# A change to a kernel

A Trainium2 kernel in raw Bass. Each change is traced through the code before it is run; then its result is given, and at the end why.

## The inputs

From the reference program:

~~~python
D_MODEL = 1024
BATCH = 1
SEQ = 512
DEPTH = 2
GRID_W = 64
CTX_LEN = 256
N_MIXERS = 3
HEAD_DIM = 64
ROPE_BASE = 10000.0
ROPE_PAIRS_PER_AXIS = HEAD_DIM // 4
Q_BLOCK = 128
NORM_EPS = 1e-6
NEG_INF = -1e30
DIFF_HEADS = D_MODEL // (2 * HEAD_DIM)
NA_HEADS = D_MODEL // HEAD_DIM
NA_KH_MAX = 8
NA_KW = 16
SWA_HEADS = D_MODEL // HEAD_DIM
SWA_KV_HEADS = SWA_HEADS // 4
SWA_WINDOW = 128
D_FF = 2816
CONV_W = 3
N_LAYERS_A = (DEPTH + N_MIXERS - 1) // N_MIXERS
N_LAYERS_B = (DEPTH + N_MIXERS - 2) // N_MIXERS
N_LAYERS_C = (DEPTH + N_MIXERS - 3) // N_MIXERS
DEPTH_2 = 1
CHUNK = 64
F_TINY = 1e-30
DN_HEADS = 4
DN_DK = 128
DN_DV = 128
DN_QK = DN_HEADS * DN_DK
DN_V = DN_HEADS * DN_DV
CONV_K = 3
HG_HEADS = 4
HG_DK = 128
HG_DV = 128
HG_K = HG_HEADS * HG_DK
HG_V = HG_HEADS * HG_DV
N_GROUPS = 4
EXPERTS_PER_GROUP = 8
N_EXPERTS = N_GROUPS * EXPERTS_PER_GROUP
TOP_K_IN_GROUP = 2
D_EXPERT = D_MODEL // 2
MOE_BLOCK = 128
N_IN = sum(IN_SIZES)
F32 = jnp.float32
def setup_inputs(seed=0):
    out = dict(first_inputs(seed))
    for name, value in second_inputs(seed + 1).items():
        if name != "x":
            out[name + "_2"] = value
    return out
def setup_inputs(seed=0):
    import zlib
    import numpy as np
    out = dict(_drawn_inputs(seed))
    spreads = {}
    factors = {'ffn_conv_b': 2.927,
     'ctx_2': 6.583,
     'c_ctx_2': 8.0,
     'b_ada_2': 2.958,
     'g_mix_2': 7.435,
     'g_ffn_2': 4.584,
     'g_final_2': 7.38,
     'dn_norm_g_2': 8.0,
     'hg_norm_g_2': 8.0,
     'b_router_grp_2': 37.717,
     'b_router_exp_2': 43.872}
    for name, (base, spread) in spreads.items():
        noise = np.random.default_rng([zlib.crc32(name.encode()), seed]).standard_normal(out[name].shape)
        drawn = base * np.exp(spread * noise) if base else spread * noise
        out[name] = jnp.asarray(drawn.astype(out[name].dtype))
    for name, factor in factors.items():
        out[name] = (out[name] * factor).astype(out[name].dtype)
    return out
~~~

## The kernel

This version passes the check below. Parts that the changes do not touch are left out, as marked.

~~~python
from contextlib import ExitStack, contextmanager
import concourse.bass as bass
import numpy as np
from concourse import mybir
from concourse.alu_op_type import AluOpType as ALU
ACT = mybir.ActivationFunctionType
F32 = mybir.dt.float32
FR = mybir.dt.float32r
U32 = mybir.dt.uint32
I32 = mybir.dt.int32
AX_X = mybir.AxisListType.X
P = 128
D = 1024
KD = D // P
TX, TC = 512, 256
TT = TX + TC
NTX, NTC = TX // P, TC // P
NT = NTX + NTC
GRID_W = 64
# ... lines 20 to 22 left out
NF = FF // P
# ... lines 24 to 26 left out
KW = 16
KH = 8
NSLOT = 14
# ... lines 30 to 46 left out
NOVER = 10
# ... lines 48 to 51 left out
LN_SHIFT = 60
VECS = {}
_at = 0
for _n, _k in (
    ("c", KD), ("c_ctx", KD), ("c2", KD), ("c_ctx2", KD),
    ("ada_b0", 48), ("ada_b1", 48), ("ada_b2", 48),
    ("norm_mix0", KD), ("norm_mix1", KD), ("norm_mix2", KD),
    ("norm_ffn0", KD), ("norm_ffn1", KD), ("norm_ffn2", KD), ("norm_out", KD), ("g_final", KD),
    ("conv0", 6 * NF), ("conv1", 6 * NF), ("conv_b0", 2 * NF), ("conv_b1", 2 * NF), ("dn_conv", 3 * 12),
    ("subln", 1), ("dn_norm", 1), ("hg_norm", 1),
):
    VECS[_n] = (_at, _k)
    _at += _k
N_VEC = _at
ROWS = {}
_at = 0
for _n, _k in (("lam", 4 * HD), ("a_log", 8), ("dt_bias", 8), ("b_router", NG + NE)):
    ROWS[_n] = (_at, _k)
    _at += _k
N_ROW = _at
CONST = {}
_at = 0
for _n, _k in (
    ("ident", P), ("ones", P), ("strict", 2 * P),
    ("window", GRID_W), ("group_rank", NG), ("expert_rank", EPG),
    ("blk", 1), ("slot0", NE), ("pick", 2 * KD - 1),
):
    CONST[_n] = (_at, _k)
# ... lines 80 to 85 stand in the diff
    row = (t // GRID_W).astype(np.float32)[:, None] * inv[None]
    col = (t % GRID_W).astype(np.float32)[:, None] * inv[None]
    ang = np.concatenate([row, row, col, col], 1).T
    ang = np.concatenate([ang, ang], 0)
    rot = np.zeros((P, P))
    for b in range(0, P, 32):
        for e in range(16):
            rot[b + 16 + e, b + e] = -1
            rot[b + e, b + 16 + e] = 1
    return np.concatenate([np.cos(ang), np.sin(ang), rot], 1).astype(np.float32)
def level_masks():
    i, j = np.arange(P)[None, :], np.arange(P)[:, None]
    level = np.zeros((P, 2, LEVELS, P), np.float32)
    for n in range(LEVELS):
        s = 1 << n
        m = (j // (2 * s) == i // (2 * s)) & (j % (2 * s) < s) & (i % (2 * s) >= s)
        level[:, 0, n], level[:, 1, n] = m, m.T
    return level
def upto():
    i, j = np.arange(P)[None, :], np.arange(P)[:, None]
    return np.stack([j <= i, j >= i], 1).astype(np.float32)
def constants():
    out = np.zeros((P, N_CONST), np.float32)
    def put(name, a):
        at, k = CONST[name]
        out[:, at:at + k] = np.asarray(a, np.float32).reshape(P, k)
    i, j = np.arange(P)[None, :], np.arange(P)[:, None]
    put("ident", i == j)
# ... lines 114 to 190 left out
def ada(K, w, also):
# ... lines 192 to 198 left out
    with ExitStack() as ctx:
# ... lines 200 to 260 left out
        def _(dve):
# ... lines 262 to 273 left out
            own = slice(0, n_cols // P)
# ... lines 275 to 280 left out
class Aside:
    def __init__(self, K, ctx, ring, weights, *segments):
        self.K, self.ring, self.weights, self.segments = K, ring, weights, segments
        self.jobs = [(layer, s, b) for layer, s, blocks in segments for b in blocks]
        self.count = len(self.jobs)
        self.vectors = sorted({(layer // 2, s) for layer, s, _ in segments})
        self.tile = [K.sb(ctx, f"aside_w{u}", [P, D]) for u in range(ring)]
        self.cond = {v: K.sb(ctx, "aside_c", [P, D]) for v in self.vectors}
        self.w_full = [K.sem("aside_w") for _ in range(ring)]
        self.taken, self.cond_full, self.cond_ready = (K.sem("aside_" + n) for n in ("taken", "cond_full", "cond_ready"))
        self.loaded = self.done = 0
    def conditions(self, sp):
        for half, s in self.vectors:
            row = self.K.c_rows[2 * half + s:2 * half + s + 1, :]
            sp.dma_start(self.cond[half, s][:], row.broadcast_to([P, D])).then_inc(self.cond_full, 16)
    def activate(self, act):
        act.wait_ge(self.cond_full, 16 * len(self.vectors))
        for v in self.vectors:
            self.K.nc.scalar.activation(self.cond[v][:], self.cond[v][:], ACT.Silu).then_inc(self.cond_ready, 1)
    def load(self, sp, n):
        for j in range(self.loaded, min(self.loaded + n, self.count)):
            layer, s, b = self.jobs[j]
            u = j % self.ring
            if j >= self.ring:
                sp.wait_ge(self.taken, j - self.ring + 1)
            sp.dma_start(self.tile[u][:], self.weights[layer, b]).then_inc(self.w_full[u], 16)
        self.loaded = min(self.loaded + n, self.count)
    def take(self, dve, n):
        for j in range(self.done, min(self.done + n, self.count)):
            layer, s, b = self.jobs[j]
            if j == 0:
                dve.wait_ge(self.cond_ready, len(self.vectors))
            u = j % self.ring
            dve.wait_ge(self.w_full[u], j // self.ring * 16 + 16)
            tile = self.tile[u]
# ... lines 316 to 324 stand in the diff
        dve.drain()
def norm(K, src, dst, weight, scale_at, shift_at, mod=True):
    nc = K.nc
    T = TX
    parts = ((0, 0, TX),)
    ones = K.const("ones")
    with ExitStack() as ctx:
        rstd = K.sb(ctx, "rstd", [P, T])
        gain = K.sb(ctx, "gain", [P, 2, KD])
        squares = K.sb(ctx, "squares", [P, KD, T]) if dst is src else dst
        ss = K.ps(ctx, "ss", [P, 1024])
        sq, summed, inv, root, scaled, gained, done = (
            K.sem("norm_" + n) for n in ("sq", "summed", "inv", "root", "scaled", "gained", "done"))
        block = ctx.enter_context(K.block())
        @block.scalar
        def _(act):
            for c in range(KD):
                nc.scalar.activation(squares[:, c, 0:T], src[:, c, 0:T], ACT.Square).then_inc(sq, 1)
            act.wait_ge(inv, 1)
            nc.scalar.activation(rstd[:], rstd[:], ACT.Sqrt).then_inc(root, 1)
            act.wait_ge(gained, 1)
            for c in range(KD):
                act.wait_ge(scaled, c + 1)
                for s, a, b in parts:
                    bias = K.mod[:, s, shift_at + c:shift_at + c + 1] if mod else 0.0
                    last = nc.scalar.activation(dst[:, c, a:b], dst[:, c, a:b], ACT.Identity,
                                                bias=bias, scale=gain[:, s, c:c + 1])
                last.then_inc(done, 1)
            act.wait_ge(done, KD)
# ... lines 354 to 377 left out
class Normed:
    def __init__(self, K, ctx, weight, scale_at, shift_at, ctx_tokens, by_column=False):
        self.K, self.weight, self.scale_at, self.shift_at, self.by_column = K, weight, scale_at, shift_at, by_column
# ... lines 381 to 393 left out
    def scalar(self, act):
# ... lines 395 to 398 left out
        for c in range(KD):
            act.wait_ge(self.scaled, c + 1)
            for s, a, b in self.spans:
                last = nc.scalar.activation(self.h[:, c, a:b], self.h[:, c, a:b], ACT.Identity,
                                            bias=self.K.mod[:, s, self.shift_at + c:self.shift_at + c + 1],
# ... lines 404 to 442 left out
def features(K, h, w, segments, tok, evac, first=None, aside=None):
    nc = K.nc
    wv = w.rearrange("(c p) n -> p c n", p=P)
    parts = ((0, TX), (TX, TT)) if tok == TT else ((0, tok),)
    n_chunks = sum(n for _, n in segments)
    with ExitStack() as ctx:
        side = Aside(K, ctx, *aside) if aside else None
# ... lines 450 to 458 left out
        def _(sp):
            visits = 0
            if side:
                (col0, n), = segments
                for c in range(n):
# ... lines 464 to 466 left out
                    if c == 1:
                        side.conditions(sp)
                    if c % 2 and c > 1:
                        side.load(sp, 5)
                side.load(sp, side.count)
                return
            for col0, n in segments:
# ... lines 474 to 479 left out
        def _(dve):
# ... lines 481 to 486 left out
            if first:
                first.gains(dve)
            split(0)
            if first:
                first.vector(dve, sums)
            if side:
                for it in range(n_chunks // 2 - 1):
                    split(it + 1)
                    side.take(dve, 5)
                side.take(dve, side.count)
                side.biases(dve)
# ... lines 498 to 501 left out
        def _(pe):
            for u in range(2):
                pe.sem_inc(acc_full[u], 1)
            if first:
                first.tensor(pe, sums)
            with pe.Fori(0, n_chunks // 2) as it:
                for u in range(2):
                    pe.wait_ge(w_split[u], it + 1)
                    pe.wait_ge(acc_free[u], it + 1)
                    for c in range(KD):
                        if first and u == 0:
                            pe.wait_ge(first.ready, c + 1)
# ... lines 514 to 518 left out
        def _(act):
            for u in range(2):
                act.sem_inc(acc_free[u], 1)
            if first:
                first.squares(act)
                first.scalar(act)
            if side:
                side.activate(act)
            with act.Fori(0, n_chunks // 2) as it:
                for u in range(2):
                    act.wait_ge(acc_full[u], it + 2)
                    evac(it * 2 + u, acc[:, u:u + 1, 0:tok]).then_inc(acc_free[u], 1)
def token_rows(K, h, w, col0, n_cols, tiles, dst, aside=None):
    nc = K.nc
    G = 256
    wv = w.rearrange("(c p) n -> p c n", p=P)
    with ExitStack() as ctx:
        side = Aside(K, ctx, *aside) if aside else None
        wt = [K.sb(ctx, f"tok_w{u}", [P, KD, G]) for u in range(2)]
        wh = [K.sb(ctx, f"tok_w_hi{u}", [P, KD, G], FR) for u in range(2)]
        wl = [K.lo(t) for t in wt]
        acc = K.ps(ctx, "tok_acc", [P, tiles, 512])
        w_full, w_hi, w_split = ([K.sem("tok_" + n) for _ in range(2)] for n in ("w_full", "w_hi", "w_split"))
        acc_full, acc_free = ([K.sem("tok_" + n) for _ in range(tiles)] for n in ("acc_full", "acc_free"))
        block = ctx.enter_context(K.block())
        @block.sync
        def _(sp):
            if side:
                for g in range(n_cols // G):
                    if g >= 2:
                        sp.wait_ge(acc_full[tiles - 1], g + 1)
                    sp.dma_start(wt[g % 2][:], wv[:, :, g * G + col0:(g + 1) * G + col0]).then_inc(w_full[g % 2], 16)
# ... lines 551 to 557 stand in the diff
                for u in range(2):
                    sp.wait_ge(acc_full[tiles - 1], it * 2 + u + 1)
                    sp.dma_start(wt[u][:], wv[:, :, at((it * 2 + u) * G + col0, G)]).then_inc(w_full[u], 16)
        @block.vector
        def _(dve):
            if side:
                for g in range(n_cols // G):
                    dve.wait_ge(w_full[g % 2], g // 2 * 16 + 16)
                    nc.vector.tensor_copy(wh[g % 2][:], wt[g % 2][:]).then_inc(w_hi[g % 2], 1)
# ... lines 567 to 573 stand in the diff
            with dve.Fori(0, n_cols // G // 2) as it:
                for u in range(2):
                    dve.wait_ge(w_full[u], it * 16 + 16)
                    nc.vector.tensor_copy(wh[u][:], wt[u][:]).then_inc(w_hi[u], 1)
                    dve.wait_ge(w_hi[u], it + 1)
                    lo_of(nc.vector, wl[u][:], wt[u][:], wh[u][:]).then_inc(w_split[u], 1)
        @block.tensor
        def _(pe):
            pe.sem_inc(acc_full[tiles - 1], 2)
            with pe.Fori(0, n_cols // G // 2) as it:
                for u in range(2):
                    pe.wait_ge(w_split[u], it + 1)
                    for t in range(tiles):
                        pe.wait_ge(acc_free[t], it * 2 + u + 1)
                        for c in range(KD):
                            last = products(nc, acc[:, t, 0:G], [a[:, c, t * P:(t + 1) * P] for a in h],
                                            (wh[u][:, c, :], wl[u][:, c, :]), c == 0, c == KD - 1)
                        last.then_inc(acc_full[t], 1)
        @block.scalar
        def _(act):
            for t in range(tiles):
                act.sem_inc(acc_free[t], 1)
            if side:
                side.activate(act)
            with act.Fori(0, n_cols // G // 2) as it:
                for u in range(2):
                    for t in range(tiles):
                        act.wait_ge(acc_full[t], it * 2 + u + (1 if t < tiles - 1 else 3))
# ... lines 602 to 630 left out
def residual(K, src, w, gate_at, tok):
    nc = K.nc
    wv = w.rearrange("(c p) n -> p c n", p=P)
    parts = ((0, 0, TX), (1, TX, TT)) if tok == TT else ((0, 0, tok),)
    with ExitStack() as ctx:
        hi = K.sb(ctx, "res_hi", [P, KD, tok], FR)
# ... lines 637 to 661 left out
                    lo_of(nc.gpsimd, wl[u][:], wt[u][:], wh[u][:]).then_inc(w_split[u], 1)
        @block.tensor
        def _(pe):
            for u in range(2):
                pe.sem_inc(acc_full[u], 1)
            with pe.Fori(0, KD // 2) as it:
                for u in range(2):
                    pe.wait_ge(w_split[u], it + 1)
                    pe.wait_ge(acc_free[u], it + 1)
                    for c in range(KD):
                        if u == 0:
                            pe.wait_ge(src_split, c + 1)
                        for _, a, b in parts:
                            last = products(nc, acc[:, u, a:b], (wh[u][:, c, :], wl[u][:, c, :]),
                                            (hi[:, c, a:b], lo[:, c, a:b]), c == 0, c == KD - 1)
                    last.then_inc(acc_full[u], 1)
        @block.vector
        def _(dve):
            for u in range(2):
                dve.sem_inc(acc_free[u], 1)
            for c in range(KD):
                nc.vector.tensor_copy(hi[:, c, :], src[:, c, 0:tok]).then_inc(hi_ready, 1)
                dve.wait_ge(hi_ready, c + 1)
                lo_of(nc.vector, lo[:, c, 0:tok], src[:, c, 0:tok], hi[:, c, :]).then_inc(src_split, 1)
            for n in range(KD):
                dve.wait_ge(acc_full[n % 2], n // 2 + 2)
                for s, a, b in parts:
                    last = nc.vector.scalar_tensor_tensor(
# ... lines 690 to 696 stand in the diff
    parts = ((0, 0, TX), (1, TX, TT)) if tok == TT else ((0, 0, tok),)
    tap0, b0 = VECS[taps][0], VECS[bias][0]
    most = max(counts)
    DOWN = KD // 2
    h = first.parts
    pieces, n0 = [], 0
    for p, count in enumerate(counts):
        pieces.append((p, n0, count, n0 // 2 + p * DOWN))
        n0 += count
    with ExitStack() as ctx:
        side = Aside(K, ctx, *aside)
        wt = [K.sb(ctx, f"up_w{u}", [P, KD, 2, P]) for u in range(2)]
        wh = [K.sb(ctx, f"up_w_hi{u}", [P, KD, 2, P], FR) for u in range(2)]
        wl = [K.lo(t) for t in wt]
        dt = [K.sb(ctx, f"down_w{u}", [P, most, P]) for u in range(2)]
        dh = [K.sb(ctx, f"down_w_hi{u}", [P, most, P], FR) for u in range(2)]
        dl = [K.lo(t) for t in dt]
        conv = K.sb(ctx, "conv", [P, 2, 2, tok])
        gated = K.sb(ctx, "gated", [P, most, tok])
        ghi = K.sb(ctx, "gated_hi", [P, most, tok], FR)
        glo = K.lo(gated)
        acc = K.ps(ctx, "ffn_acc", [P, 2, 2, 1024])
        sums = acc[:, 1, 1, :]
        up_full, up_hi, up_split, down_full, down_hi, down_split, acc_full, acc_free, mid, tapped, silu, out = (
            [K.sem("ffn_" + n) for _ in range(2)]
            for n in ("up_full", "up_hi", "up_split", "down_full", "down_hi", "down_split", "acc_full", "acc_free", "mid",
                      "tapped", "silu", "out"))
        gated_ready, context_full = K.sem("ffn_gated"), K.sem("ffn_context")
        block = ctx.enter_context(K.block())
        @block.sync
        def _(sp):
            def load_up(n0, it, u):
                for s in range(2):
                    sp.dma_start(wt[u][:, :, s, :], uv[:, :, s, at((it * 2 + u + n0) * P, P)]).then_inc(up_full[u], 16)
            def load_down(n0, count, it, u):
                sp.dma_start(dt[u][:, 0:count, :], dv[:, n0:n0 + count, at((it * 2 + u) * P, P)]).then_inc(down_full[u], 16)
            for u in range(2):
                load_up(0, 0, u)
            side.conditions(sp)
            if context:
                sp.dma_start(*context).then_inc(context_full, 16)
            for p, n0, count, v0 in pieces:
                for u in range(2):
# ... lines 740 to 759 stand in the diff
        def _(pool):
            pool.wait_ge(up_hi[0], 1)
            lo_of(nc.gpsimd, wl[0][:], wt[0][:], wh[0][:]).then_inc(up_split[0], 1)
        @block.tensor
        def _(pe):
            first.tensor(pe, sums)
            for p, n0, count, v0 in pieces:
                with pe.Fori(0, count // 2) as it:
                    for u in range(2):
                        pe.wait_ge(up_split[u], it + (n0 // 2 + 1))
                        pe.wait_ge(acc_free[u], it + (v0 + 1))
                        for s in range(2):
                            for c in range(KD):
                                if (p, u, s) == (0, 0, 0):
                                    pe.wait_ge(first.ready, c + 1)
                                for _, a, b in parts:
                                    last = products(nc, acc[:, u, s, a:b], (wh[u][:, c, s, :], wl[u][:, c, s, :]),
                                                    [t[:, c, a:b] for t in h], c == 0, c == KD - 1)
                        last.then_inc(acc_full[u], 1)
                with pe.Fori(0, DOWN) as it:
                    for u in range(2):
                        pe.wait_ge(down_split[u], it + (p * DOWN + 1))
                        pe.wait_ge(acc_free[u], it + (v0 + count // 2 + 1))
                        for c in range(count):
                            if u == 0:
                                pe.wait_ge(gated_ready, n0 + c + 1)
                            for _, a, b in parts:
# ... lines 787 to 790 left out
        def _(act):
# ... lines 792 to 797 left out
            def pair(n0, v0, it, more):
                for u in range(2):
# ... lines 800 to 804 left out
                    for s in range(2):
                        last = nc.scalar.activation(conv[:, u, s, :], acc[:, u, s, 0:tok], ACT.Identity,
                                                    bias=K.vecs[:, at(n + (b0 + n0 + s * NF))],
# ... lines 808 to 811 left out
            first.squares(act)
            for p, n0, count, v0 in pieces:
                hi_up(n0 // 2, 0)
                if p == 0:
                    first.scalar(act)
                    side.activate(act)
# ... lines 818 to 826 left out
        def _(dve):
# ... lines 828 to 834 left out
                dve.sem_inc(acc_free[u], 1)
                dve.sem_inc(out[u], 1)
            first.gains(dve)
            first.vector(dve, sums)
            lo_up(0, 1)
            for p, n0, count, v0 in pieces:
                def gates(it, u):
                    n = it * 2 + u
                    dve.wait_ge(mid[u], it + (n0 // 2 + 1))
                    for s in range(2):
                        for _, a, b in parts:
                            nc.vector.scalar_tensor_tensor(
                                conv[:, u, s, a + 1:b], acc[:, u, s, a:b - 1], K.vecs[:, at(n + (tap0 + n0 + s * NF))],
                                conv[:, u, s, a + 1:b], ALU.mult, ALU.add)
                    dve.drain()
                    for s in range(2):
                        for _, a, b in parts:
                            last = nc.vector.scalar_tensor_tensor(
                                conv[:, u, s, a:b - 1], acc[:, u, s, a + 1:b],
                                K.vecs[:, at(n + (tap0 + n0 + 4 * NF + s * NF))],
                                conv[:, u, s, a:b - 1], ALU.mult, ALU.add)
                    last.then_inc(tapped[u], 1)
                    dve.drain()
                    dve.sem_inc(acc_free[u], 1)
                    dve.wait_ge(silu[u], it + (n0 // 2 + 1))
                    nc.vector.tensor_tensor(gated[:, at(n), 0:tok], conv[:, u, 0:1, :], conv[:, u, 1:2, :],
                                            ALU.mult).then_inc(out[u], 1)
                    dve.wait_ge(out[u], it + (n0 // 2 + 2))
# ... lines 863 to 875 stand in the diff
                        last = nc.vector.scalar_tensor_tensor(
# ... lines 877 to 890 stand in the diff
    pick, ident = K.const("pick"), K.const("ident")
    with ExitStack() as ctx:
        sq = K.sb(ctx, "hn_sq", [P, 2, tok])
        rstd = K.sb(ctx, "hn_rstd", [chunks, tok])
        ss = K.ps(ctx, "hn_ss", [P, 1024])
        spread = K.ps(ctx, "hn_spread", [P, 2, 1024])
        sq_full, summed, inv, root, spread_full, done = (
            K.sem("hn_" + n) for n in ("sq", "summed", "inv", "root", "spread", "done"))
        block = ctx.enter_context(K.block())
        @block.scalar
        def _(act):
            for n in range(chunks):
                if n >= 2:
                    act.wait_ge(summed, n - 1)
                nc.scalar.activation(sq[:, n % 2, :], src[:, n, 0:tok], ACT.Square).then_inc(sq_full, 1)
            act.wait_ge(inv, 1)
            nc.scalar.activation(rstd[:], rstd[:], ACT.Sqrt).then_inc(root, 1)
        @block.tensor
        def _(pe):
            for n in range(chunks):
                pe.wait_ge(sq_full, n + 1)
                for p, q in parts:
                    last = nc.tensor.matmul(ss[0:chunks, p:q], pick[:, KD - 1 - n:KD - 1 - n + chunks], sq[:, n % 2, p:q],
                                            start=(n == 0), stop=(n == chunks - 1))
                last.then_inc(summed, 1)
            pe.wait_ge(root, 1)
            for n in range(chunks):
                if n >= 2:
                    pe.wait_ge(done, n - 1)
# ... lines 920 to 924 left out
        def _(dve):
            dve.wait_ge(summed, chunks)
            nc.vector.tensor_scalar(rstd[:], ss[0:chunks, 0:tok], a, eps, ALU.mult, ALU.add)
            dve.drain()
            nc.vector.reciprocal(rstd[:], rstd[:]).then_inc(inv, 1)
            for n in range(chunks):
                dve.wait_ge(spread_full, n + 1)
                nc.vector.scalar_tensor_tensor(dst[:, n, 0:tok], src[:, n, 0:tok], gain[n], spread[:, n % 2, 0:tok],
                                               ALU.mult, ALU.mult).then_inc(done, 1)
            dve.drain()
def attention(K, q, k, v, o, diff, bias_rows):
# ... lines 936 to 941 left out
    with ExitStack() as ctx:
# ... lines 943 to 954 left out
        S = K.ps(ctx, "scores", [P, 2, 3 * 512])
        tp = K.ps(ctx, "turned", [P, 2 * 512])
        if not diff:
            sb_ = K.sb(ctx, "biased", [P, 2, 2, TX])
            bias = [K.sb(ctx, f"bias{u}", [P, 2, NSLOT, GRID_W]) for u in range(2)]
# ... lines 960 to 976 left out
        if not diff:
            @block.sync
            def _(sp):
                with sp.Fori(0, 4) as it:
                    for u in range(2):
                        hh = it * 2 + u
                        sp.wait_ge(m_ready, hh * NQ + NQ)
                        for j in range(2):
                            head = (hh * 2 + j)
                            sp.dma_start(bias[u][0:64, j], bias_rows[at(head), :, 1:1 + NSLOT, :].rearrange(
                                "h c s k -> c (h s) k")).then_inc(bias_full[u], 16)
                            sp.dma_start(bias[u][64:128, j], bias_rows[at(head), :, 0:NSLOT, :].rearrange(
                                "h c s k -> c (h s) k")).then_inc(bias_full[u], 16)
        @block.tensor
        def _(pe):
            pe.sem_inc(pv, 2)
            pe.sem_inc(t_ready, 2 * NA)
            def scores(u, g, qt):
                b = qt % 2
                pe.wait_ge(e_done, g + 1)
                for j in range(2):
                    half = slice(64 * j, 64 * j + 64)
                    q_tile = qs[u][half, 0, qt * P:(qt + 1) * P]
                    image = S[:, b, j * TX:(j + 1) * TX]
                    context = S[:, b, 2 * TX + j * TC:2 * TX + (j + 1) * TC]
# ... lines 1002 to 1005 left out
                    nc.tensor.matmul(context, q_tile, ks[u][half, 0, TX:TT], start=True, stop=True).then_inc(
# ... lines 1007 to 1026 left out
            def pairs(it, more):
                for u in range(2):
# ... lines 1029 to 1033 left out
                    for j in range(NA):
                        rows = slice(0, P) if diff else slice(64 * j, 64 * j + 64)
# ... lines 1036 to 1050 left out
        def _(dve):
# ... lines 1052 to 1064 left out
            def maxima(u, g, qt):
# ... lines 1066 to 1071 left out
                else:
                    at_row = KH - 1 - 2 * qt
                    for j in range(2):
                        nc.vector.scalar_tensor_tensor(
                            sb_[:, b, j, :], S[:, b, j * TX:(j + 1) * TX], scale,
                            bias[u][:, j, at_row - 1:at_row - 1 + GRID_H, :].rearrange("p s k -> p (s k)"),
# ... lines 1078 to 1115 left out
            def first_maxima(it, u):
                if not diff:
                    dve.wait_ge(bias_full[u], it * 64 + 64)
                    for j in range(2):
                        nc.vector.tensor_tensor(bias[u][:, j], bias[u][:, j], K.const("window").unsqueeze(1).broadcast_to(
# ... lines 1121 to 1137 left out
        def _(act):
# ... lines 1139 to 1146 left out
            def exps(g, qt):
# ... lines 1148 to 1150 left out
                for j in range(2):
                    if qt < NTX:
                        src = S[:, b, j * TX:(j + 1) * TX] if diff else sb_[:, b, j, :]
                        nc.scalar.activation(prob[:, b, j, 0:TX], src, ACT.Exp, bias=nm[:, b, j:j + 1],
                                             scale=scale if diff else 1.0, accum_out=rs[:, b, 0, j:j + 1])
                    nc.scalar.activation(prob[:, b, j, TX:TT], S[:, b, 2 * TX + j * TC:2 * TX + (j + 1) * TC], ACT.Exp,
                                         bias=nm[:, b, j:j + 1], scale=scale, accum_out=rs[:, b, 1, j:j + 1])
                act.drain()
                act.sem_inc(e_done, 1)
            def take(hh, g, qt):
                for j in range(NA):
                    act.wait_ge(t_ready, g * NA + j + 1 + 2 * NA)
                    if qt == 0 and j == 0:
                        act.wait_ge(pv, hh + 2)
                    if qt < NTX:
                        last = nc.scalar.copy(pT[:, j, :, qt * P:(qt + 1) * P],
                                              tp[:, 0:TT].rearrange("p (k q) -> p k q", k=NT))
                    else:
                        last = nc.scalar.copy(pTc[:, :, (qt - NTX) * P:(qt - NTX + 1) * P],
                                              tp[:, TX:TT].rearrange("p (k q) -> p k q", k=NTC))
                    last.then_inc(t_out, 1)
            def pairs(it, more):
                for u in range(2):
                    hh = it * 2 + u
                    g0 = hh * NQ
                    for qt in range(NQ):
                        if qt + 1 < NQ or u == 0 or more:
                            exps(g0 + qt + 1, (qt + 1) % NQ)
                        take(hh, g0 + qt, qt)
                    act.wait_ge(pv, hh + 3)
                    nc.scalar.copy(o[:, at(hh), 0:TQ], tp[:, 0:TQ].unsqueeze(1)).then_inc(t_out, 1)
            exps(0, 0)
            with act.Fori(0, 3) as it:
                pairs(it, True)
            pairs(3, False)
def first_block(K, io):
    nc = K.nc
    for i in range(2):
        kind = "a" if i == 0 else "b"
        tok = TT if i == 0 else TX
        start = ((K.x[:], io["xT"].rearrange("(c p) t -> p c t", p=P)), (K.consts[:], io["consts"]), (K.rows[:], io["rows"]))
        K.mod = K.mods[:, i]
        with ExitStack() as ctx:
            if i == 0:
                K.rotary = K.sb(ctx, "rotary", [P, 2 * TX + P])
                ada(K, io["ada_first"], start + ((K.rotary[:], io["rotary"]),))
                qk = K.sb(ctx, "qk", [P, 2 * KD, TT])
                q, k = qk[:, 0:KD, :], qk[:, KD:2 * KD, :]
            else:
                q, k = K.sb(ctx, "q", [P, KD, tok]), K.sb(ctx, "k", [P, KD, TT])
            v = K.sb(ctx, "v", [P, NT, D])
            w = io[kind + "_wqkv"][0]
            with ExitStack() as proj:
                h = Normed(K, proj, f"norm_mix{i}", 8, 0, True)
                if i == 0:
                    features(K, h.parts, w, ((0, 2 * KD),), TT, lambda n, sums: nc.scalar.copy(qk[:, at(n), :], sums), first=h,
                             aside=(4, io["ada_t"], (0, 0, range(ADA_FIRST, 4 * KD)), (0, 1, range(ADA_FIRST, 4 * KD))))
                else:
# ... lines 1209 to 1215 stand in the diff
            attention(K, q, k, v, o, i == 0, io["bias_rows"])
            if i == 0:
                head_norm(K, o, KD, tok, o, 1.0 / P, EPS, [K.subln[:]] * KD)
            residual(K, o, io[kind + "_wo"][0], 16, tok)
        with ExitStack() as ctx:
# ... lines 1221 to 1227 stand in the diff
    nc = K.nc
    wv = w.rearrange("(c p) n -> p c n", p=P)
    parts = ((0, TX), (TX, TT))
    tap0 = VECS["dn_conv"][0]
    n_chunks = DNQKV // P
    h = first.parts
    with ExitStack() as ctx:
        wt = [K.sb(ctx, f"dni_w{u}", [P, KD, P]) for u in range(2)]
        wh = [K.sb(ctx, f"dni_w_hi{u}", [P, KD, P], FR) for u in range(2)]
        wl = [K.lo(t) for t in wt]
        conv = K.sb(ctx, "dni_conv", [P, 2, TT])
        acc = K.ps(ctx, "dni_acc", [P, 2, 1024])
        sums = K.ps(ctx, "dni_norm", [P, 1024])
        level_full = K.sem("dni_level")
        w_full = [K.sem("dni_w_full") for _ in range(2)]
        acc_full = [K.sem("dni_acc_full") for _ in range(2)]
        mid = [K.sem("dni_mid") for _ in range(2)]
        acc_free = [K.sem("dni_acc_free") for _ in range(2)]
        out = [K.sem("dni_out") for _ in range(2)]
        w_hi, w_split = ([K.sem("dni_" + n) for _ in range(2)] for n in ("w_hi", "w_split"))
        block = ctx.enter_context(K.block())
        @block.sync
        def _(sp):
            with sp.Fori(0, n_chunks // 2) as it:
                for u in range(2):
                    sp.wait_ge(acc_full[u], it + 1)
                    sp.dma_start(wt[u][:], wv[:, :, at((it * 2 + u) * P, P)]).then_inc(w_full[u], 16)
# ... lines 1255 to 1263 left out
        def _(pe):
            for u in range(2):
                pe.sem_inc(acc_full[u], 1)
            first.tensor(pe, sums)
            with pe.Fori(0, n_chunks // 2) as it:
                for u in range(2):
                    pe.wait_ge(w_split[u], it + 1)
                    pe.wait_ge(acc_free[u], it + 1)
                    for c in range(KD):
                        if u == 0:
                            pe.wait_ge(first.ready, c + 1)
# ... lines 1275 to 1279 left out
        def _(act):
# ... lines 1281 to 1296 left out
            first.squares(act)
            hi_weights(0, 0)
            first.scalar(act)
# ... lines 1300 to 1303 left out
        def _(dve):
            for u in range(2):
                dve.sem_inc(acc_free[u], 1)
            first.gains(dve)
            first.vector(dve, sums)
# ... lines 1309 to 1321 left out
def dn_gates(K, h, w, beta, g):
    nc = K.nc
    with ExitStack() as ctx:
# ... lines 1325 to 1330 left out
        w_full, w_split, summed, biased, exped, done = (
            K.sem("ba_" + n) for n in ("w", "split", "summed", "biased", "exped", "done"))
# ... lines 1333 to 1362 left out
        def _(act):
# ... lines 1364 to 1367 left out
            nc.scalar.activation(l[:], e[:], ACT.Ln, bias=1.0)
            act.drain()
            act.sem_inc(exped, 1)
            nc.scalar.activation(beta[:], beta[:], ACT.Sigmoid).then_inc(done, 1)
            act.wait_ge(done, 1)
# ... lines 1373 to 1377 left out
def deltanet(K, qkv, beta, g, o):
# ... lines 1379 to 1386 left out
    with ExitStack() as ctx:
# ... lines 1388 to 1395 left out
        S = K.sb(ctx, "dn_S", [P, 2, 2, P])
# ... lines 1397 to 1411 left out
        def _(sp):
            sp.wait_ge(zero_ready, 1)
            for rows, first in ((K.x_rows, 0), (K.y_rows, NE)):
                for b in range(first, NE + NOVER):
# ... lines 1416 to 1419 left out
        def _(pool):
            nc.gpsimd.memset(zero[:], 0.0).then_inc(zero_ready, 1)
            with pool.Fori(0, HEADS) as it:
# ... lines 1423 to 1429 left out
                for n in range(LEVELS):
# ... lines 1431 to 1444 left out
                    if n in (2, 3):
                        own = slice((n - 2) * NT, (n - 1) * NT)
# ... lines 1447 to 1451 left out
                    if n in (5, 6):
                        own = slice((n - 5) * NT, (n - 4) * NT)
# ... lines 1454 to 1457 left out
        def _(pe):
            pe.sem_inc(head_done, 1)
            with pe.Fori(0, HEADS) as it:
# ... lines 1461 to 1501 left out
                def second_products(n):
# ... lines 1503 to 1508 left out
                    for s in range(4 * q, 4 * q + 4):
                        cols = slice((s % 4) * P, (s % 4 + 1) * P)
# ... lines 1511 to 1585 left out
        def _(dve):
# ... lines 1587 to 1589 left out
            with dve.Fori(0, HEADS) as it:
# ... lines 1591 to 1607 left out
                for d in range(2):
                    own = slice(d * NT, (d + 1) * NT)
# ... lines 1610 to 1620 left out
                for n in range(UNITS):
                    lev, q = divmod(n, 3)
                    own = slice(4 * q, 4 * q + 4)
# ... lines 1624 to 1719 left out
def hgrn(K, q, fi, kk, o):
# ... lines 1721 to 1727 left out
    with ExitStack() as ctx:
# ... lines 1729 to 1734 left out
        S = ekd[:].rearrange("p (d t) i -> p d t i", d=2)
# ... lines 1736 to 1765 left out
        def _(pe):
            pe.sem_inc(head_done, 1)
            with pe.Fori(0, HEADS) as it:
# ... lines 1769 to 1789 left out
                for n in range(UNITS):
# ... lines 1791 to 1793 left out
                    for c in range(NTX):
                        cols = slice(c * P, (c + 1) * P)
# ... lines 1796 to 1834 left out
        def _(dve):
# ... lines 1836 to 1841 left out
            with dve.Fori(0, HEADS) as it:
                dve.wait_ge(head_done, it + 1)
                for d in range(2):
                    own = slice(d * NT, (d + 1) * NT)
# ... lines 1846 to 1999 left out
def moe(K, h, w_router, w_experts, x_rows, y_rows, gate, dest, blocks, raw, sc):
# ... lines 2001 to 2003 left out
    with ExitStack() as ctx:
        w_full, logits, shifted, exps, shifted2, exps2, assigned, counts, be_ready, bp_ready, dest_ready, turned, rows_out, routed = (
            K.sem("rt_" + n) for n in ("w", "logits", "shifted", "exps", "shifted2", "exps2", "assigned", "counts", "be", "bp",
# ... lines 2007 to 2027 left out
        cnt, nb, ca, cb, start = (K.sb(sc, "cnt_" + n, [P, NE]) for n in ("n", "blocks", "a", "b", "start"))
# ... lines 2029 to 2054 left out
        def n_over(engine):
            return engine.value_load(blocks[0:1, NOVER:NOVER + 1], min_val=0, max_val=NOVER)
# ... lines 2057 to 2064 left out
        def _(sp):
# ... lines 2066 to 2091 left out
            with sp.Fori(0, NOVER // 2) as it:
                for u in range(2):
                    with sp.If(it * 2 + u < n):
                        e = sp.value_load(blocks[0:1, at(it * 2 + u)], min_val=0, max_val=NE - 1)
# ... lines 2096 to 2112 left out
        def _(pe):
# ... lines 2114 to 2133 left out
            last.then_inc(counts, 1)
# ... lines 2135 to 2146 left out
        def _(dve):
# ... lines 2148 to 2215 left out
            dve.wait_ge(counts, 1)
# ... lines 2217 to 2235 left out
            nc.vector.tensor_copy(blocks[0:1, NOVER:NOVER + 1], src[0:1, NE - 1:NE])
# ... lines 2237 to 2255 left out
            nc.vector.tensor_copy(blocks[0:1, 0:NOVER], bp[0:1, 0:NOVER])
# ... lines 2257 to 2259 left out
        def _(pe):
# ... lines 2261 to 2267 left out
            def up_tile(it, u, j, acc, r):
                pe.wait_ge(tile_lo[j], it * 2 + (u + 1))
                for c in range(KD // 2):
                    k, cols = (j % 2) * KD // 2 + c, slice(c * DE, (c + 1) * DE)
# ... lines 2272 to 2280 left out
            def down_tile(it, u, j, r):
                pe.wait_ge(tile_lo[j], it * 2 + (u + 1))
                for c in range(KE // 2):
                    k = (j % 2) * KE // 2 + c
                    for n in range(2):
                        cols = slice(c * D + n * 512, c * D + (n + 1) * 512)
# ... lines 2287 to 2335 left out
        def _(act):
# ... lines 2337 to 2347 left out
            def activate(it, u, done):
                act.wait_ge(used, done + LEAD + 1)
# ... lines 2350 to 2353 left out
            def take(it, u, done, again=True):
                act.wait_ge(used, done + LEAD + 1)
                if again:
                    act.wait_ge(y_stored[u], it * 16)
                nc.scalar.copy(y[u][:], yp[0:MB, :]).then_inc(y_out, 1)
# ... lines 2359 to 2361 left out
            def step(it, u, prev=True, more=True, again=True):
# ... lines 2363 to 2375 left out
                if prev:
                    take(*q, p0 + 5, again)
# ... lines 2378 to 2395 left out
            take(it, 1, 6 * NE + 5)
            store(it, 1)
            n = n_over(act)
            with act.Fori(0, NOVER // 2) as jt:
                for u in range(2):
                    with act.If(jt * 2 + u < n):
# ... lines 2402 to 2410 left out
                        take(e, u, p0 + 5)
# ... lines 2412 to 2417 left out
        def _(dve):
# ... lines 2419 to 2424 left out
            def hidden(it, u, done):
                dve.wait_ge(silu, it * 2 + (u + 1))
                dve.wait_ge(used, done + LEAD + 1)
# ... lines 2428 to 2510 left out
def second_block(K, io):
    nc = K.nc
    w_in = io["w_in_2"][0]
    K.mod = K.mods[:, 2]
    normed = lambda ctx, *how: Normed(K, ctx, "norm_mix2", 8, 0, *how)
    with ExitStack() as ctx:
        o = K.sb(ctx, "branches", [P, 2 * HEADS, TX])
        masks = K.sb(ctx, "level", [P, 2 * LEVELS * P + HEADS * P + 2 * P])
        K.level = masks[:, 0:2 * LEVELS * P].rearrange("p (d n i) -> p d n i", d=2, n=LEVELS)
        K.lb = masks[:, 2 * LEVELS * P:2 * LEVELS * P + HEADS * P]
        K.incl = masks[:, 2 * LEVELS * P + HEADS * P:]
        odn, ohg = o[:, 0:HEADS, :], o[:, HEADS:2 * HEADS, :]
        with ExitStack() as dn:
            qkv = K.sb(dn, "dn_qkv", [P, 3 * HEADS, TT])
            beta, g = (K.sb(dn, n, [P, NT, 8]) for n in ("dn_beta", "dn_g"))
            with ExitStack() as proj:
                h = normed(proj, True)
                dn_inputs(K, h, w_in, qkv, (masks[:], io["level"]))
# ... lines 2529 to 2531 left out
        with ExitStack() as hg:
            fi = K.sb(hg, "hg_fi", [P, NT, 3 * HEADS * P])
            q = K.sb(hg, "hg_qs", [P, HEADS, TX])
            with ExitStack() as proj:
                h = normed(proj, True, True)
                features(K, h.parts, w_in, ((C_HQ, HEADS),), TX,
                         lambda n, sums: nc.scalar.activation(q[:, at(n), :], sums, ACT.Silu), first=h)
# ... lines 2539 to 2544 left out
        with ExitStack() as gating:
            z = K.sb(gating, "z", [P, 2 * HEADS, TX])
            features(K, h.parts, w_in, ((C_Z_DN, HEADS), (C_Z_HG, HEADS)), TX,
                     lambda n, sums: nc.scalar.activation(z[:, at(n), :], sums, ACT.Silu), first=h)
# ... lines 2549 to 2552 left out
        merge(K, h.parts, w_in, dn, io["w_br_dn_2"][0], hg, io["w_br_hg_2"][0], m)
        residual(K, m, io["w_out_2"][0], 16, TX)
    with ExitStack() as ctx:
        gate = K.sb(ctx, "gate", [P, TOPK, NTX])
        dest = K.sb(ctx, "dest", [P, TOPK, NTX], U32)
        with ExitStack() as rt:
            blocks = K.sb(rt, "blocks", [1, NOVER + 1], I32)
            raw = [K.sb(rt, f"exp_raw{r}", [P, TILE]) for r in range(2 * TILES)]
            with ExitStack() as sc:
                h = K.sb(sc, "ffn_h", [P, KD, TX])
                norm(K, K.x, h, "norm_ffn2", 32, 24)
                moe(K, h, io["w_router"], io["w_experts"], K.x_rows, K.y_rows, gate, dest, blocks, raw, sc)
# ... lines 2565 to 2574 left out
def program(nc, io, out):
    with ExitStack() as whole:
        K = Core(nc)
        K.x = K.sb(whole, "x", [P, KD, TT])
        K.consts = K.sb(whole, "consts", [P, N_CONST])
        K.vecs = K.sb(whole, "vecs", [P, N_VEC])
        K.rows = K.sb(whole, "rows", [P, N_ROW])
        K.cond = K.sb(whole, "cond", [P, 4 * KD])
        K.mods = K.sb(whole, "mods", [P, 3, 2, 48])
        K.c_rows = io["c_rows"]
        K.subln = K.sb(whole, "subln", [P, 1])
        K.x_rows = nc.dram_tensor("x_rows", (NSL, D), F32, kind="Internal").ap()
        K.y_rows = nc.dram_tensor("y_rows", (NSL, D), F32, kind="Internal").ap()
        K.x_zeroed = nc.alloc_semaphore("x_rows_zeroed")
        load_vectors(K, io["vecs"])
        first_block(K, io)
        second_block(K, io)
        store(K, out)
def layout(inputs):
    f = {k: np.asarray(v) for k, v in inputs.items()}
    rows = lambda a: np.ascontiguousarray(a).reshape(-1, P)
    taps = lambda a: rows(a)
# ... lines 2597 to 2614 left out
    bias = wide[:, :, np.where(inside, dx, 2 * KW - 1)]
# ... lines 2616 to 2618 left out
    out["ada_first"] = ada[0][:, 0:ADA_FIRST * P]
    out["ada_t"] = np.stack([w.T.reshape(6 * KD, P, D) for w in ada])
# ... lines 2621 to 2628 left out
    out["bias_rows"] = bias.transpose(0, 2, 1, 3)
# ... lines 2630 to 2635 left out
def kernel(**inputs):
# ... lines 2637 to 2640 left out
    io = {k: nc.dram_tensor(f"in_{k}", a.shape, mybir.dt.from_np(a.dtype), kind="ExternalInput").ap()
          for k, a in arrays.items()}
    out = nc.dram_tensor("out_x", (D, TX), F32, kind="ExternalOutput").ap()
    program(nc, io, out)
    r = run_bass_kernel_spmd(nc, [{f"in_{k}": a for k, a in arrays.items()}], core_ids=[0])
    return np.ascontiguousarray(r.results[0]["out_x"].T)[None]
~~~

## The check

Each version is built for the chip and then run in the instruction-level simulator with its race detector on. The run must end, and the outputs must be finite and agree with the reference within bounds. A version can fail by a data race, a semaphore race, a deadlock, NaN or inf, wrong values, a read of memory that it has not written, or a refusal by the build. The simulator fills memory that was never written with NaN and refuses most reads of bytes that still belong to an earlier tile. The race detector takes semaphore waits and drains, with what follows from them, as order. Queue order serves between TensorE's matmuls and transposes, except in the row-tile case below; on another engine it does not order a compute instruction's write after an earlier compute instruction's read, whatever the distance. It also counts as data races, when nothing orders them, two engines on one PSUM bank and 32-partition quadrant, reads included; two matmuls from different row tiles of one tiling mode into one bank and quadrant; and two Pool instructions in which different Q7 cores both read or both write the same 16 partitions, the cores being counted from each operand's start partition. A wait on an engine's compute instruction covers its earlier compute instructions. Most reads of SBUF or PSUM bytes last written under another tensor's name are refused, padding included.

## Change 1, to the kernel above

~~~diff
--- before.py
+++ after.py
@@ -80,6 +80,7 @@
     _at += _k
 N_CONST = _at
 ADA_FIRST = 2 * KD
+PER_VISIT = 2
 def rotary():
     inv = np.float32(10000.0) ** (-np.arange(16, dtype=np.float32) / np.float32(16))
     t = np.arange(TX)
@@ -316,9 +317,9 @@
             self.K.nc.vector.scalar_tensor_tensor(tile[:], tile[:], 1.0, self.cond[layer // 2, s][:], ALU.mult, ALU.mult,
                                                   accum_out=self.K.mods[:, layer, s, b:b + 1]).then_inc(self.taken, 1)
         self.done = min(self.done + n, self.count)
-    def biases(self, dve):
-        dve.wait_ge(self.taken, self.count)
-        for layer, s, blocks in self.segments:
+    def biases(self, dve, some=slice(None)):
+        dve.wait_ge(self.taken, self.done)
+        for layer, s, blocks in self.segments[some]:
             own = slice(blocks[0], blocks[-1] + 1)
             out = self.K.mods[:, layer, s, own]
             self.K.nc.vector.tensor_tensor(out, out, self.K.vec(f"ada_b{layer}")[:, own], ALU.add)
@@ -551,7 +552,7 @@
                     if g == 1:
                         side.conditions(sp)
                     if g > 0:
-                        side.load(sp, 10)
+                        side.load(sp, 6)
                 side.load(sp, side.count)
                 return
             with sp.Fori(0, n_cols // G // 2) as it:
@@ -567,7 +568,7 @@
                     dve.wait_ge(w_hi[g % 2], g // 2 + 1)
                     lo_of(nc.vector, wl[g % 2][:], wt[g % 2][:], wh[g % 2][:]).then_inc(w_split[g % 2], 1)
                     if g > 0:
-                        side.take(dve, 10)
+                        side.take(dve, 6)
                 side.take(dve, side.count)
                 side.biases(dve)
                 return
@@ -690,7 +691,7 @@
                         K.x[:, n, a:b], acc[:, n % 2, a:b], K.mod[:, s, n + gate_at:n + gate_at + 1],
                         K.x[:, n, a:b], ALU.mult, ALU.add)
                 last.then_inc(acc_free[n % 2], 1)
-def ffn(K, first, w_up, w_down, counts, taps, bias, gate_at, tok, aside, per_visit, context=None):
+def ffn(K, first, w_up, w_down, counts, taps, bias, gate_at, tok, aside, urgent, context=None):
     nc = K.nc
     uv = w_up.rearrange("(c p) (s n) -> p c s n", p=P, s=2)
     dv = w_down.rearrange("(c p) n -> p c n", p=P)
@@ -740,20 +741,23 @@
                     if p > 0:
                         sp.wait_ge(acc_full[u], v0)
                     load_down(n0, count, 0, u)
-                with sp.Fori(0, count // 2 - 1) as it:
+                for it in range(count // 2 - 1):
                     for u in range(2):
+                        side.load(sp, PER_VISIT)
                         sp.wait_ge(acc_full[u], it + (v0 + 1))
                         load_up(n0, it + 1, u)
                 if p + 1 < len(pieces):
                     for u in range(2):
+                        side.load(sp, PER_VISIT)
                         sp.wait_ge(acc_full[u], v0 + count // 2)
                         load_up(n0 + count, 0, u)
+                else:
+                    side.load(sp, 2 * PER_VISIT)
                 for n in range(2 * DOWN):
                     if n >= 2:
                         sp.wait_ge(acc_full[n % 2], n // 2 + (v0 + count // 2))
                         load_down(n0, count, n // 2, n % 2)
-                        side.load(sp, per_visit)
-                side.load(sp, 2 * per_visit)
+                    side.load(sp, PER_VISIT)
             if context:
                 sp.wait_ge(context_full, 16)
         @block.gpsimd
@@ -863,13 +867,17 @@
                     nc.vector.tensor_copy(ghi[:, at(n), 0:tok], gated[:, at(n), 0:tok])
                     dve.drain()
                     lo_of(nc.vector, glo[:, at(n), 0:tok], gated[:, at(n), 0:tok], ghi[:, at(n), 0:tok]).then_inc(gated_ready, 1)
-                with dve.Fori(0, count // 2 - 1) as it:
+                for it in range(count // 2 - 1):
                     for u in range(2):
                         gates(it, u)
                         lo_up(it + (n0 // 2 + 1), u)
+                        side.take(dve, PER_VISIT)
                 for u in range(2):
                     gates(count // 2 - 1, u)
                     lo_down(count, p * DOWN, u)
+                    side.take(dve, PER_VISIT)
+                if p == 0 and urgent:
+                    side.biases(dve, slice(0, urgent))
                 for n in range(2 * DOWN):
                     dve.wait_ge(acc_full[n % 2], n // 2 + (v0 + count // 2 + 1))
                     for s, a, b in parts:
@@ -877,14 +885,13 @@
                             K.x[:, n, a:b], acc[:, n % 2, 0, a:b], K.mod[:, s, n + gate_at:n + gate_at + 1],
                             K.x[:, n, a:b], ALU.mult, ALU.add)
                     last.then_inc(acc_free[n % 2], 1)
-                    side.take(dve, per_visit - 1)
                     if n + 2 < 2 * DOWN:
                         lo_down(count, p * DOWN + n // 2 + 1, n % 2)
                     elif p + 1 < len(pieces):
                         lo_up((n0 + count) // 2, n % 2)
-                    side.take(dve, 1)
+                    side.take(dve, PER_VISIT)
                 dve.drain()
-            side.biases(dve)
+            side.biases(dve, slice(urgent, None))
 def head_norm(K, src, chunks, tok, dst, a, eps, gain):
     nc = K.nc
     parts = ((0, TX), (TX, TT)) if tok == TT else ((0, tok),)
@@ -1209,7 +1216,7 @@
                     features(K, h.parts, w, ((0, KD),), tok, lambda n, sums: nc.scalar.copy(q[:, at(n), :], sums), first=h)
                     features(K, h.parts, w, ((D, KD),), TT, lambda n, sums: nc.scalar.copy(k[:, at(n), :], sums))
                 token_rows(K, h.parts, w, 2 * D, D, NT, v,
-                           (2, io["ada_t"], (0, 0, range(4 * KD, 6 * KD)), (0, 1, range(4 * KD, 6 * KD))) if i == 0 else None)
+                           (2, io["ada_t"], (0, 0, range(4 * KD, 5 * KD)), (0, 1, range(4 * KD, 5 * KD))) if i == 0 else None)
             o = K.sb(ctx, "o", [P, KD, tok])
             if i == 0:
                 rope(K, qk, 2 * KD)
@@ -1221,7 +1228,8 @@
             h = Normed(K, ctx, f"norm_ffn{i}", 32, 24, i == 0)
             ffn(K, h, io["ffn_up"][i], io["ffn_down"][i], ((8, 8, 6), (12, 10))[i],
                 f"conv{i}", f"conv_b{i}", 40, tok,
-                ((2, 4)[i], io["ada_t"], (i + 1, 0, range(0, 6 * KD)), (i + 1, 1, range(0, ADA_FIRST))), 3 + i,
+                ((2, 4)[i], io["ada_t"]) + tuple((0, s, range(5 * KD, 6 * KD)) for s in range(2) if i == 0) +
+                ((i + 1, 0, range(0, 6 * KD)), (i + 1, 1, range(0, ADA_FIRST))), 2 if i == 0 else 0,
                 ((K.x[:, :, TX:TT], io["ctx2T"].rearrange("(c p) t -> p c t", p=P)) if i == 1 else None))
     norm(K, K.x, K.x, "norm_out", 0, 0, mod=False)
 def dn_inputs(K, first, w, dst, masks):
~~~

### Trace

1. The hunks, in order.
 - `PER_VISIT = 2` is a new constant.
 - `Aside.biases` gains `some`. It waits for `taken` at `self.done` and walks `self.segments[some]`, writing columns of `K.mods`.
 - `token_rows` `sync` and `vector`: `side.load` and `side.take` go from 10 to 6 per group (tiles `aside_w`, semaphores `aside_w`, `taken`).
 - `ffn` signature: `per_visit` becomes `urgent`.
 - `ffn` `sync`: the up loop is unrolled. `side.load(sp, PER_VISIT)` is placed before each up wait, and in the down loop on every visit, n = 0 and n = 1 included.
 - `ffn` `vector`: the up loop is unrolled. Takes of 2 follow each `lo_up` and `lo_down`, an early `biases` follows piece 0's up half, and the down loop takes 2 only after its split.
 - `first_block`: `token_rows` segments shrink to blocks 32..39; `ffn` at i = 0 gains blocks 40..47 of layer 0 for s = 0, 1 and `urgent` = 2.

2. Job counts.
 - `token_rows` has 8 + 8 = 16 jobs. Groups g = 1, 2, 3 offer 6 each, so 6, 6, 4.
 - `ffn` i = 0 has 8 + 8 + 48 + 16 = 80 jobs on a ring of 2.
 - `ffn` i = 1 has 48 + 16 = 64 jobs on a ring of 4.
 - Visits at i = 0 offer, over counts (8, 8, 6), 16 + 16, 16 + 16 and 12 + 16 = 92 on both `sync` and `vector`, which covers 80.
 - At i = 1 counts (12, 10) offer 24 + 16 + 20 + 16 = 76, which covers 64.

3. Are all modulation columns still produced before use? `features` makes 16..31 and `token_rows` makes 32..39, the scale at 32 that `Normed` reads in `ffn`. Gate columns 40..47 are read in piece 0's down loop. The takes before `side.biases(dve, slice(0, urgent))` number 3·2·2 + 2·2 = 16, exactly jobs 0..15, both urgent segments. `dve.wait_ge(self.taken, self.done)` waits for 16, and `biases` ends in `dve.drain()`. The final `slice(urgent, None)` adds the remaining segments once each. The columns are complete and biased once.

4. Can `token_rows` stall? `sync` at g = 1 issues `wt[1]`, the conditions, then jobs 0..5. Job 2 waits `taken` >= 1. `vector` at g = 1 needs only `w_full[1]`, already issued, then takes 0..5. At g = 2 the wait `acc_full[tiles - 1]` >= 3 is 2 from the initial increment plus group 0 on the tensor engine, which needs the group 0 split and `acc_free` >= 1, given at the start. Groups 2 and 3 repeat the pattern with jobs 6..11 and 12..15. No cycle there.

5. `ffn` i = 0, up half of piece 0, with n0 = 0, v0 = 0 and count = 8.
 - `sync` it = 0, u = 0: jobs 0, 1 go without a wait, then `acc_full[0]` >= 1, then `load_up(0, 1, 0)`.
 - `sync` u = 1: job 2 waits `taken` >= 1, job 3 waits 2. `vector` runs `gates(0, 0)`, `lo_up(1, 0)` and takes 0, 1; the weights for that split were issued before the blocking job load. It proceeds.
 - Middle, it = 1, u = 0: jobs 4, 5 wait for `taken` 3 and 4, supplied after `lo_up(1, 1)`, whose weights were issued the visit before.
 - End: jobs 12..15 go before `load_up(8, 0, u)`. `vector` takes them after `lo_down(count, 0, u)`, whose weights were loaded ahead of the loop. Both sides stand at 16.

6. Operand forms after unrolling: `gates`, `lo_up` and `load_up` now get plain integers. The earlier code already called `load_up(0, 0, u)`, `lo_up(0, 1)` and `gates(count // 2 - 1, u)` that way, with the same operands, so legality is settled.

7. Down half of piece 0, `sync` side.
 - n = 0: no weight load. `side.load` issues jobs 16, 17, needing `taken` >= 15 and 16. Both hold after the up half.
 - n = 1: no weight load. `side.load` reaches job 18, and `sp.wait_ge(self.taken, j - self.ring + 1)` with ring 2 demands `taken` >= 17, that is, job 16 taken.
 - n = 2: only here come `sp.wait_ge(acc_full[0], 5)` and `load_down(0, 8, 1, 0)`, the second fill of `dt[0]`.

 Does `vector` take job 16 without that fill?

8. `vector` side, n = 0. It waits `acc_full[0]` >= 0 + 4 + 1 = 5, the first down product, which needs only the first fill of `dt[0]`. After the residual update, n + 2 = 2 < 8, so `lo_down(count, 1, 0)` comes next. Only then does `side.take(dve, PER_VISIT)` take jobs 16 and 17. The split with index 1 works on the second contents of `dt[0]`, which `load_down(0, 8, 1, 0)` brings. The body of `lo_down` is left out, but its index argument is the visit number, and splitting `dt[0]` correctly requires the wait for that visit's high part, made from that fill.

9. The cycle: `sync` at n = 1 waits for `taken` = 17. `vector` would raise it in the take after `lo_down(count, 1, 0)`. That split waits for the second fill of `dt[0]`, and `sync` issues that fill at n = 2, behind its own wait. No other engine increments `taken`, and the second fill has no other issuer. The removed code loaded jobs only inside `if n >= 2`, after `load_down`, and took `per_visit - 1` of them before the split, so it had no such cycle.

10. Could the tensor engine or the drained increments release either side? Down visit it = 1, u = 0 itself waits on `down_split[0]` >= 2, which the blocked split produces. It stops too.

11. The same spot at i = 1 has a ring of 4. If k is the first job at n = 0, job k + 2 at n = 1 needs `taken` >= k - 1 and job k + 3 needs k, both true. At n = 2 `load_down` precedes the jobs. That block would run; it is never reached.

12. Weighing: columns, counts, biases and operands close. The ring of 2 in the first `ffn` gives a circular wait on every schedule, at job 18 in piece 0's down half, before any output exists. An unseen element is the wait inside `lo_down`, without which the split would read stale weights. The forecast is a deadlock.

Verdict before the run: it deadlocks (chance of passing: 4 in 100).

### Result

The version deadlocked.

~~~text
DeadlockException: Deadlock detected!
simulate(): machine quiescent with 19 timeline(s) still parked — deadlock:
  core 0 I-3223: parked on SemWait { wait: SyncWait { sync_type: semaphore, id: 219, ant_name: Some("aside_taken_218"), wait_mode: sem_ge_imm, wait_value: Some(17), wait_reg: None }, receive_overhead_ns: 0 }
  core 0 I-3678: parked on SemWait { wait: SyncWait { sync_type: semaphore, id: 232, ant_name: Some("ffn_down_split_248"), wait_mode: sem_ge_reg, wait_value: None, wait_reg: Some("PE_tmp_3674") }, receive_overhead_ns: 12 }
  core 0 I-4569: parked on SemWait { wait: SyncWait { sync_type: semaphore, id: 228, ant_name: Some("ffn_down_full_244"), wait_mode: sem_ge_reg, wait_value: None, wait_reg: Some("Activation_tmp_4566") }, receive_overhead_ns: 8 }
  core 0 I-5080: parked on SemWait { wait: SyncWait { sync_type: semaphore, id: 230, ant_name: Some("ffn_down_hi_246"), wait_mode: sem_ge_imm, wait_value: Some(2), wait_reg: None }, receive_overhead_ns: 7 }
[cut]
~~~

## Trying a fix

Step 9: `aside_taken_218` at 17 is `sync` before job 18; `ffn_down_hi_246` at 2 is likely the wait inside `lo_down`; `ffn_down_full_244` and `ffn_down_split_248` await the same refill. The message is cut. Jobs must follow `load_down`, which keeps takes behind splits.

~~~diff
--- before.py
+++ after.py
@@ -758,5 +758,6 @@
                         sp.wait_ge(acc_full[n % 2], n // 2 + (v0 + count // 2))
                         load_down(n0, count, n // 2, n % 2)
-                    side.load(sp, PER_VISIT)
+                        side.load(sp, PER_VISIT)
+                side.load(sp, 2 * PER_VISIT)
             if context:
                 sp.wait_ge(context_full, 16)
~~~

The refill for visit n = 2 now precedes jobs 16 and 17, and jobs 18 and 19 follow the next refill, so each split has its weights. Each piece still offers 16 jobs in its down half, 92 and 76 in all, against 80 and 64. Later pieces repeat the up half that already ran. The last piece's four jobs before its down loop need only takes behind weights already issued. A hidden race past piece 0 is the remaining risk. Chance of passing: 90 in 100.

The patched version passed the check.

The run confirms that the patched version ends and agrees with the reference; it was not run on a chip. The patch cures the fault and gives up the job loads at visits n = 0 and n = 1: in piece 0, jobs 16 to 19 are loaded at n = 2 and n = 3 instead, and the last four jobs of the down half, 28 to 31, move behind the down loop. "Jobs must follow `load_down`" is too strong: at n = 2, jobs 16 and 17 could also go ahead of it, since they need only `taken` 15 and 16. The wait inside `lo_down` was a guess at left-out lines, marked likely.

## Why change 1 failed

The rule comes from the code: an engine's stream does not pass its own unmet wait, so a job load may stand before a weight load only if its ring wait can be met without that weight load. Before the change, `load_down` at n = 2 stood ahead of the down half's first job load, which protected these lines. A chip would hang as well; the Trainium skill's page on hangs names unsatisfiable semaphore waits. Not run on a chip.

The trace in hindsight. The forecast was right, and by the true cause: steps 7 to 9 decided it. Recounting confirms 92 and 76 jobs offered, 16 taken before the down half, and the waits 15, 16, 17 and 5. One side remark is false. Step 9 says "The removed code loaded jobs only inside `if n >= 2`"; the removed code also had `side.load(sp, 2 * per_visit)` after the loop. Step 8 inferred the wait inside the left-out `lo_down`; the parked waits bear that inference out. Step 11's placement of jobs for the ring of 4 was never reached in the failing run, and the patched version, which passed, places them differently.

To carry over. When prefetches into a small ring move ahead of other loads on one queue, compute the ring wait of each job at each visit and check that the consumer can free that slot without a load that stands behind the wait.
